# Transformer blocks with gated mixing, cross-attention, experts, sparse and differential attention

A Trainium2 kernel in Tile, and a series of changes to it. Each change is traced through the code, then its result is given.

The kernel runs two transformer blocks over 256 tokens held in two 128-row tiles `x`, which stay in SBUF as the residual stream. Most weights are loaded by DMA into a `raw` tile and split into `whi` and `wlo`, so a product is made of three matmuls that accumulate in one PSUM bank. ScalarE and VectorE read the banks out, apply norms, gates and softmax, and write the next operands. The `ada` chunks, which make the modulation vectors in the DRAM tile `mod`, are loaded and multiplied in small steps between the other work. Tile draws the order from the accesses to each tile and from the slots of each tag; generators run by `skewed`, `tick` and `drain` set the order of the code.

## The inputs

The reference program's inputs, by name, type and shape:

~~~text
x: float32 [1, 256, 1024]
mem: float32 [1, 256, 1024]
norm_mix_g: float32 [1, 1024]
w_in: float32 [1, 1024, 6144]
conv_a_w: float32 [1, 31, 512]
conv_a_b: float32 [1, 512]
ln_a_g: float32 [1, 512]
ln_a_b: float32 [1, 512]
w_a_out: float32 [1, 512, 1024]
w_pool_grp: float32 [1, 4, 128, 256]
pool_scale: float32 [1, 1024]
conv_c_w: float32 [1, 3, 512]
w_c_out: float32 [1, 512, 1024]
w_o: float32 [1, 1024, 1024]
norm_x_g: float32 [1, 1024]
norm_mem_g: float32 [1, 1024]
w_xq: float32 [1, 1024, 1024]
w_xkv: float32 [1, 1024, 2048]
w_xo: float32 [1, 1024, 1024]
norm_ffn_g: float32 [1, 1024]
w_rg: float32 [1, 1024, 4]
b_rg: float32 [1, 4]
w_re: float32 [1, 1024, 16]
b_re: float32 [1, 16]
w_e_gate: float32 [1, 16, 1024, 256]
w_e_up: float32 [1, 16, 1024, 256]
w_e_down: float32 [1, 16, 256, 1024]
norm_f_g: float32 [1024]
c_2: float32 [1, 1024]
positions_2: int32 [1, 256]
ln_mix_g_2: float32 [2, 1024]
ln_mlp_g_2: float32 [2, 1024]
w_ada_2: float32 [2, 1024, 6144]
b_ada_2: float32 [2, 6144]
w_mlp_in_2: float32 [2, 1024, 4096]
w_mlp_out_2: float32 [2, 4096, 1024]
nsa_w_in_2: float32 [1, 1024, 2608]
nsa_b_gate_2: float32 [1, 48]
nsa_q_gain_2: float32 [1, 64]
nsa_k_gain_2: float32 [1, 3, 64]
nsa_pe_k_2: float32 [1, 32, 64]
nsa_w_ck1_2: float32 [1, 2048, 128]
nsa_w_ck2_2: float32 [1, 128, 64]
nsa_pe_v_2: float32 [1, 32, 64]
nsa_w_cv1_2: float32 [1, 2048, 128]
nsa_w_cv2_2: float32 [1, 128, 64]
nsa_w_out_2: float32 [1, 1024, 1024]
diff_w_in_2: float32 [1, 1024, 3072]
diff_q_gain_2: float32 [1, 64]
diff_k_gain_2: float32 [1, 64]
diff_lq1_2: float32 [1, 64]
diff_lk1_2: float32 [1, 64]
diff_lq2_2: float32 [1, 64]
diff_lk2_2: float32 [1, 64]
diff_subln_g_2: float32 [1, 128]
diff_w_out_2: float32 [1, 1024, 1024]
~~~

## The kernel

This version passes the check below. Parts that the changes do not touch are left out, as marked.

~~~python
import math
from contextlib import ExitStack
import numpy as np
import concourse.bass as bass
import concourse.tile as tile
from concourse import mybir
from concourse._compat import with_exitstack
from concourse.masks import make_identity
F32 = mybir.dt.float32
F32R = mybir.dt.float32r
BF = mybir.dt.bfloat16
I32 = mybir.dt.int32
AF = mybir.ActivationFunctionType
OP = mybir.AluOpType
AX = mybir.AxisListType
P = 128
S = 256
D = 1024
KD = 8
CH = 1024
NS2 = 8
EPS = 1e-6
NEG = -1e30
NOSYNC = mybir.DependencyInfo(mybir.DependencyClass.NoSync, mybir.DependencyReason.DATA)
@with_exitstack
def two_blocks_kernel(ctx, tc, A, out, dbg=None):
    nc = tc.nc
    V, SC, G, T = nc.vector, nc.scalar, nc.gpsimd, nc.tensor
    cp = ctx.enter_context(tc.tile_pool(name="consts", bufs=1))
    wr = ctx.enter_context(tc.tile_pool(name="wraw", bufs=6))
    wh = ctx.enter_context(tc.tile_pool(name="whl", bufs=6))
    act = ctx.enter_context(tc.tile_pool(name="act", bufs=2))
    sm = ctx.enter_context(tc.tile_pool(name="small", bufs=4))
    pp = ctx.enter_context(tc.tile_pool(name="psum", bufs=8, space=bass.MemoryType.PSUM))
    dp = ctx.enter_context(tc.tile_pool(name="dram", bufs=1, space=bass.MemoryType.DRAM))
    def dump(name, aps):
        if dbg is not None and name in dbg:
            for dst, src in zip(dbg[name], aps):
                nc.sync.dma_start(dst, src)
    def bank(name="ps"):
        return pp.tile([P, 512], F32, tag="ps", name=name)
    def bcast_row(ap1d, n):
        return bass.AP(tensor=ap1d.tensor, offset=ap1d.offset, ap=[[0, P], [1, n]])
    fence = {}
    def behind(e, ins):
        if e in fence:
            tc.add_manual_dep(ins.ins, fence[e].ins.name, NOSYNC, reason="behind the norm")
        return ins
    def wload(parts, n):
        raw = wr.tile([P, CH], F32, tag="raw", name="raw")
        for view, src in parts:
            nc.sync.dma_start(view(raw), src)
        hi = wh.tile([P, CH], F32R, tag="whi", name="whi")
        lo = wh.tile([P, CH], F32R, tag="wlo", name="wlo")
        behind("A", SC.activation(hi[:, :n], raw[:, :n], AF.Copy))
        behind("V", V.tensor_tensor(lo[:, :n], raw[:, :n], hi[:, :n].bitcast(F32), op=OP.subtract))
        return hi, lo
    class wmat:
        def __init__(self, w2d, K, c0, cols, n=None):
            self.nk = min(K, CH // cols)
            self.src = (w2d, K, c0, cols)
            self.res = []
            self.load(n)
        def load(self, n=None):
            w2d, K, c0, cols = self.src
            nk = self.nk
            while len(self.res) < K and n != 0:
# ... lines 68 to 70 left out
                for k in range(nk):
                    self.res.append(tuple(w[:, k * cols:(k + 1) * cols] for w in hl))
                n = None if n is None else n - 1
            return self
        def __getitem__(self, k):
            return self.res[k]
    def mm_fm(ps, w, x, xk, c, first, last, ncol=P):
        (whi, wlo), (xh, xl) = w, x
        T.matmul(ps, whi[:, c:c + ncol], xh[:, xk, :], start=first, stop=False)
        T.matmul(ps, whi[:, c:c + ncol], xl[:, xk, :], start=False, stop=False)
        T.matmul(ps, wlo[:, c:c + ncol], xh[:, xk, :], start=False, stop=last)
    def mm_tm(ps, xT, xk, t0, w, first, last):
        xh, xl = xT
        T.matmul(ps, xh[:, xk, t0:t0 + P], w[0], start=first, stop=False)
        T.matmul(ps, xh[:, xk, t0:t0 + P], w[1], start=False, stop=False)
        T.matmul(ps, xl[:, xk, t0:t0 + P], w[0], start=False, stop=last)
    def fm_block(w2d, K, c0, x, w=None):
        w = w.load() if w else wmat(w2d, K, c0, 256)
        ps = bank("fm")
        for f in range(2):
            for k in range(K):
                mm_fm(ps[:, f * S:(f + 1) * S], w[k], x, k, f * P, k == 0, k == K - 1)
        tick()
        return ps.rearrange("p (f q) -> p f q", f=2)
    def tm_block(w2d, c0, xT, emit, cols=512, w=None):
        w = w.load() if w else wmat(w2d, KD, c0, cols)
        for t in range(2):
            ps = bank("tm")
            for k in range(KD):
                mm_tm(ps[:, :cols], xT, k, t * P, w[k], k == 0, k == KD - 1)
            tick()
            later(emit(t, ps))
    def act_pair(name="aT"):
        return (act.tile([P, KD, S], F32R, tag="aTh", name=name + "h"),
                act.tile([P, KD, S], F32R, tag="aTl", name=name + "l"))
    pending = []
    def later(gen):
        if next(gen, pending) is not pending:
            pending.append(gen)
    def tick():
        for gen in list(pending):
            if next(gen, pending) is pending:
                pending.remove(gen)
    def drain():
        while pending:
            tick()
    def skewed(gens, fill=None):
        live, gens, r = [], list(gens), 0
        while gens or live:
            if gens:
                live.insert(0, gens.pop(0))
            live = [g for g in live if next(g, live) is not live]
            if fill is not None:
                fill(r)
            r += 1
    def hilo(hi, lo, src):
        return {"A": SC.activation(hi, src, AF.Copy),
                "V": V.tensor_tensor(lo, src, hi.bitcast(F32), op=OP.subtract)}
    def inv_rms(ss, n, scale, tag, pool=None):
        pool = pool or sm
        if tag:
            h, y, t = (pool.tile([P, n], F32, tag=tag + c, name="ir_" + c) for c in "hyt")
        else:
            h, t = (v[:, :n] for v in [pool.tile([P, 2, S], F32, tag="sg", name="ir_ht", bufs=4)] for v in (v[:, 0], v[:, 1]))
            y = pool.tile([P, n], F32, name="ir_y")
# ... lines 136 to 142 left out
    HALVES = (slice(0, 512), slice(512, 1024))
    def warm_sqrt():
        w = sm.tile([P, 1], F32, tag="warm", name="warm")
        SC.activation(w, epsc, AF.Sqrt)
    def sum_sq(x, tag="ss"):
        junk = act.tile([P, 512], BF, tag="junk", name="junk", bufs=1)
        ss = sm.tile([P, 2], F32, tag=tag, name="ss")
        for c, cs in enumerate(HALVES):
            SC.activation(junk, x[:, cs], AF.Square, accum_out=ss[:, c:c + 1])
        return ss
    def row_rstd(ss, tag="r1"):
        v = sm.tile([P, 4], F32, tag=tag + "v", name="rv")
        V.tensor_scalar(v[:, 0:1], ss[:, 0:1], 1.0 / D, EPS, op0=OP.mult, op1=OP.add)
        V.tensor_scalar(v[:, 1:2], v[:, 0:1], -0.5, None, op0=OP.mult)
        SC.activation(v[:, 2:3], ss[:, 1:2], AF.Sqrt, bias=v[:, 0:1], scale=1.0 / D)
        V.tensor_scalar(v[:, 1:2], ss[:, 1:2], -0.5 / D, v[:, 1:2], op0=OP.mult, op1=OP.add)
        return newton(v, tag)
    def newton(v, tag):
        r = sm.tile([P, 1], F32, tag=tag, name="r")
        V.reciprocal(r, v[:, 2:3])
        V.scalar_tensor_tensor(v[:, 3:4], r, v[:, 1:2], r, op0=OP.mult, op1=OP.mult)
        V.scalar_tensor_tensor(r, v[:, 3:4], 1.5, r, op0=OP.add, op1=OP.mult)
        return r
    def norm_tm(x, gain, add=None, dst=None):
        u = dst if dst is not None else act.tile([P, D], F32, tag="hn", name="hn")
# ... lines 168 to 171 left out
        for c, cs in enumerate(HALVES):
            if add is not None:
                V.scalar_tensor_tensor(u[:, cs], u[:, cs], r, add[:, cs], op0=OP.mult, op1=OP.add)
            elif c == 0:
                V.tensor_scalar(u[:, cs], u[:, cs], r, None, op0=OP.mult)
            else:
                SC.activation(u[:, cs], u[:, cs], AF.Copy, scale=r)
        return u
    def norms(gain, add=None):
        hT = act_pair("hT")
        fence.clear()
        for t in range(2):
            last = to_fm(norm_tm(x[t], gain, add), hT, t)
        fence.update(last)
        return hT
    def to_fm(h, aT, t):
        hi, lo = aT
        for c in range(2):
            ps = bank()
            for j in range(4):
                T.transpose(ps[:, j * P:(j + 1) * P], h[:, (4 * c + j) * P:(4 * c + j + 1) * P], ident)
            last = hilo(hi[:, 4 * c:4 * c + 4, t * P:(t + 1) * P], lo[:, 4 * c:4 * c + 4, t * P:(t + 1) * P],
                        ps.rearrange("p (j q) -> p j q", j=4))
        return last
    def out_proj(aT, w2d, resid, gate=None):
        warm_sqrt()
        for n in range(2):
            cs = slice(512 * n, 512 * n + 512)
            def emit(t, ps):
                if gate is None:
                    V.tensor_tensor(resid[t][:, cs], ps, resid[t][:, cs], op=OP.add)
                else:
                    tmp = act.tile([P, 512], F32, tag="w2k", name="gtmp")
                    V.tensor_tensor(tmp, ps, gate[:, cs], op=OP.mult)
                    V.tensor_tensor(resid[t][:, cs], tmp, resid[t][:, cs], op=OP.add)
                yield
            tm_block(w2d, 512 * n, aT, emit)
    ident = cp.tile([P, P], F32, name="ident")
    make_identity(nc, ident)
    ones = cp.tile([P, P], F32, name="ones")
    V.memset(ones, 1.0)
    epsc = cp.tile([P, 1], F32, name="epsc")
    V.memset(epsc, EPS)
    x = [cp.tile([P, D], F32, name=f"x{t}") for t in range(2)]
    for t in range(2):
        nc.sync.dma_start(x[t], A["x"][0, t * P:(t + 1) * P, :])
    def bc(a, shape):
        return a.to_broadcast([P] + shape)
    identb = cp.tile([P, P], BF, name="identb")
    V.tensor_copy(identb, ident)
    jp = act.tile([P, P], F32, tag="w2k", name="jp")
    G.iota(jp, pattern=[[1, P]], base=0, channel_multiplier=-1, allow_small_or_imprecise_dtypes=True)
    cmask = cp.tile([P, 2, P], BF, name="cmask")
    for j in range(2):
        V.tensor_scalar(cmask[:, j, :], jp, 0.0, NEG, op0=OP.is_gt, op1=OP.mult)
    pos_i = cp.tile([P, 2], I32, name="pos_i")
    with nc.allow_non_contiguous_dma(reason="positions"):
        nc.sync.dma_start(pos_i, A["positions_2"][0].rearrange("(t p) -> p t", p=P))
    pos = cp.tile([P, 2], F32, name="pos")
    V.tensor_copy(pos, pos_i)
    inv = np.float32(500000.0) ** (-np.arange(0, 16, 2, dtype=np.float32) / np.float32(16))
    ang = cp.tile([P, 2, 8], F32, name="ang")
    for j in range(8):
        V.tensor_scalar(ang[:, :, j], pos, float(inv[j]), None, op0=OP.mult)
    MAGIC = 1.5 * 2.0 ** 23
    kk = cp.tile([P, 2, 8], F32, name="kk")
# ... lines 238 to 245 left out
    sin = cp.tile([P, 2, 8], F32, name="sin")
    cos = cp.tile([P, 2, 8], F32, name="cos")
# ... lines 248 to 253 left out
    mod = dp.tile([2, 6 * D], F32, name="mod")
    cond = cp.tile([P, KD], F32, name="cond")
    def load_cond():
        crow = act.tile([KD, P], F32, tag="w2k", name="crow")
        nc.sync.dma_start(crow, A["c_2"][0].rearrange("(k p) -> k p", p=P))
        ps = bank()
        T.transpose(ps[:, :KD], crow, ident[:KD, :KD])
        sg = sm.tile([P, KD], F32, tag="csg", name="csg", bufs=1)
        SC.activation(sg, ps[:, :KD], AF.Sigmoid)
        V.tensor_tensor(cond, ps[:, :KD], sg, op=OP.mult)
# ... lines 264 to 266 left out
    def ada_load(n=1, pool=None):
        for _ in range(n):
            if not ada_todo:
                return
            i, c0, kk = ada_todo.pop(0)
            src = A["w_ada_2"][i, kk * P:(kk + 1) * P, c0:c0 + 1536]
            if pool is None:
                r = []
                for u in range(2):
                    raw = wr.tile([P, CH], F32, tag="raw", name="rawa")
                    nc.sync.dma_start(raw[:, :768], src[:, 768 * u:768 * u + 768])
                    r += [raw[:, 0:384], raw[:, 384:768]]
            else:
                raw = pool.tile([P, 1536], F32, tag="ada", name="ada")
                nc.sync.dma_start(raw, src)
                r = [raw[:, 384 * j:384 * j + 384] for j in range(4)]
            ada_ready.append((i, c0, kk, r))
    def ada_mm(n=1):
        for _ in range(n):
            if not ada_ready:
                return
            i, c0, kk, r = ada_ready.pop(0)
            if kk == 0:
                ada_ps.append(bank("ada"))
            ps = ada_ps[-1]
            for j in range(4):
                T.matmul(ps[32 * j:32 * j + 32, :384], cond[:, kk:kk + 1].to_broadcast([P, 32]), r[j],
                         start=kk == 0, stop=kk == KD - 1, skip_group_check=True)
            if kk == KD - 1:
                bt = act.tile([P, 512], F32, tag="w2k", name="adb")
                G.memset(bt[:, :384], 0.0)
                for j in range(4):
                    nc.sync.dma_start(bt[32 * j:32 * j + 1, :384], A["b_ada_2"][i:i + 1, c0 + 384 * j:c0 + 384 * j + 384])
                V.tensor_tensor(bt[:, :384], ps[:, :384], bt[:, :384], op=OP.add)
                for j in range(4):
                    nc.sync.dma_start(mod[i:i + 1, c0 + 384 * j:c0 + 384 * j + 384], bt[32 * j:32 * j + 1, :384])
    def ada_step(n=1, pool=None):
        for _ in range(n):
            if not ada_ready:
                ada_load(1, pool)
            ada_mm(1)
    GB = [1]
    def gain_tile(ap1d, name="gb"):
        g = act.tile([P, D], F32, tag="gb", name=name, bufs=GB[0])
        nc.sync.dma_start(g, bcast_row(ap1d, D))
        return g
    with tc.tile_pool(name="kv", bufs=1) as kvp:
        kT = kvp.tile([P, KD, S], F32, name="kT")
        vM = kvp.tile([P, 2, D], F32, name="vM")
        wkv = A["w_xkv"][0]
        def xkv(aM):
            for c in range(4):
                ps = fm_block(wkv, KD, 256 * c, aM)
                SC.activation(kT[:, 2 * c:2 * c + 2, :], ps, AF.Copy)
            for n in range(2):
                def emit(t, ps):
                    SC.activation(vM[:, t, 512 * n:512 * n + 512], ps, AF.Copy)
                    yield
                tm_block(wkv, D + 512 * n, aM, emit)
# ... lines 326 to 331 left out
        with tc.tile_pool(name="mix", bufs=1) as mx:
            chv = mx.tile([P, 4, 40], F32, name="chv")
            rows = mx.tile([37, 512], F32, tag="sg", name="rows", bufs=4)
# ... lines 335 to 342 left out
            psrow = mx.tile([KD, P], F32, tag="sg", name="psrow", bufs=4)
# ... lines 344 to 346 left out
            pscol = mx.tile([P, KD], F32, name="pscol")
            V.tensor_copy(pscol, ps[:, :KD])
            icnt = mx.tile([P, 4, 16], F32, name="icnt")
# ... lines 350 to 354 left out
            def big(name, n):
                return mx.tile([P, 4, n], F32, tag="t4", name=name, bufs=4)
            def proj(c, w=None):
                return fm_block(win, KD, 256 * c, hT, w)
            apad = big("apad", S + 30)
            V.memset(apad[:, :, 0:30], 0.0)
            acv = mx.tile([P, 4, S], F32, name="acv")
            def conv(c):
                n = 0
                for j in range(31):
                    for f in (2 * c, 2 * c + 1):
                        if j == 0:
                            V.tensor_scalar(acv[:, f, :], apad[:, f, 0:S], chv[:, f, 0:1], chv[:, f, 31:32],
                                            op0=OP.mult, op1=OP.add)
                        else:
                            V.scalar_tensor_tensor(acv[:, f, :], apad[:, f, j:j + S], chv[:, f, j:j + 1],
                                                   acv[:, f, :], op0=OP.mult, op1=OP.add)
# ... lines 372 to 374 left out
            for c in range(2):
                pv = proj(c, None if c else w0)
                pg = proj(2 + c)
                sg = mx.tile([P, 2, S], F32, tag="sg", name="sg", bufs=4)
                SC.activation(sg, pg, AF.Sigmoid)
                V.tensor_tensor(apad[:, 2 * c:2 * c + 2, 30:30 + S], pv, sg, op=OP.mult)
                if c == 0:
                    aM = act_pair("memT")
                    gm = gain_tile(A["norm_mem_g"][0])
                    for t in range(2):
                        m = act.tile([P, D], F32, tag="hn", name="memx")
# ... lines 386 to 391 left out
            cT = (mx.tile([P, 4, S], F32R, tag="acTh", name="cTh"), mx.tile([P, 4, S], F32R, tag="acTl", name="cTl"))
            for c in range(2):
                px = proj(6 + c)
                sg = mx.tile([P, 2, S], F32, tag="sg", name="cx", bufs=4)
# ... lines 396 to 398 left out
                cv = mx.tile([P, 2, S], F32, tag="sg", name="cv", bufs=4)
# ... lines 400 to 421 left out
            pT = (mx.tile([P, 4, S], F32R, name="pTh"), mx.tile([P, 4, S], F32R, name="pTl"))
# ... lines 423 to 428 left out
            def conv_norm():
                onesc = mx.tile([P, P], F32, tag="sg", name="onesc", bufs=4)
# ... lines 431 to 450 left out
                aT.extend(mx.tile([P, 4, S], F32R, tag="acT" + c, name="aL" + c) for c in "hl")
                hilo(*aT, acv)
            mf = mx.tile([P, KD, S], F32, name="mf")
            for o in range(4):
                g1 = proj(16 + o)
                s1 = mx.tile([P, 2, S], F32, tag="sg", name="s1", bufs=4)
                SC.activation(s1, g1, AF.Sigmoid)
                wp = wmat(A["w_pool_grp"][0, o], 1, 0, 256)
                ps = bank()
                for f in range(2):
                    mm_fm(ps[:, f * S:(f + 1) * S], wp[0], pT, o, f * P, True, True)
                mo = mf[:, 2 * o:2 * o + 2, :]
                for f in range(2):
                    V.scalar_tensor_tensor(mf[:, 2 * o + f, :], ps[:, f * S:(f + 1) * S],
                                           pscol[:, 2 * o + f:2 * o + f + 1], s1[:, f, :],
                                           op0=OP.mult, op1=OP.mult)
                g2 = proj(20 + o)
                s2 = mx.tile([P, 2, S], F32, tag="sg", name="s2", bufs=4)
                SC.activation(s2, g2, AF.Sigmoid)
                ps = fm_block(A["w_c_out"][0], 4, 256 * o, cT)
                V.tensor_tensor(s2, ps, s2, op=OP.mult)
                V.tensor_tensor(mo, mo, s2, op=OP.add)
                if o == 2:
                    drain()
# ... lines 475 to 477 left out
            for o in range(2):
                s0 = mx.tile([P, 2, S], F32, tag="sg", name="s0", bufs=4)
                SC.activation(s0, proj(12 + o), AF.Sigmoid)
                s0s.append(s0)
            drain()
            for o in range(4):
                if o >= 2:
                    s0 = mx.tile([P, 2, S], F32, tag="sg", name="s0", bufs=4)
                    SC.activation(s0, proj(12 + o), AF.Sigmoid)
                    s0s.append(s0)
                s0 = s0s[o]
                ps = fm_block(A["w_a_out"][0], 4, 256 * o, aT)
                mo = mf[:, 2 * o:2 * o + 2, :]
                V.tensor_tensor(s0, ps, s0, op=OP.mult)
                V.tensor_tensor(mo, mo, s0, op=OP.add)
                hilo(mT[0][:, 2 * o:2 * o + 2, :], mT[1][:, 2 * o:2 * o + 2, :], mo)
        with tc.tile_pool(name="xa", bufs=2) as xp, tc.tile_pool(name="ad", bufs=7) as ad:
            out_proj(mT, A["w_o"][0], x)
            dump("x1", x)
            ada_load(6, ad)
            g = gain_tile(A["norm_x_g"][0])
            wq = wmat(A["w_xq"][0], KD, 0, 256)
            hT = norms(g)
            ada_mm(6)
            ada_load(7, ad)
            oT = act_pair("oT")
            scale = 256 ** -0.5
            def head(h):
                ps = fm_block(A["w_xq"][0], KD, 256 * h, hT, None if h else wq)
                qT = xp.tile([P, 2, S], F32, name="qT")
                SC.activation(qT, ps, AF.Copy)
# ... lines 509 to 514 left out
                mxs = sm.tile([P, 2], F32, tag="xm", name="xm")
                V.reduce_max(mxs, ps.rearrange("p (t m) -> p t m", t=2), axis=AX.X)
                nb = sm.tile([P, 2], F32, tag="xnb", name="xnb")
                V.tensor_scalar(nb, mxs, -scale, None, op0=OP.mult)
                E = xp.tile([P, 2, S], F32, name="E")
                se = sm.tile([P, 2], F32, tag="xse", name="xse")
# ... lines 521 to 523 left out
                rs = sm.tile([P, 2], F32, tag="xrs", name="xrs")
# ... lines 525 to 532 left out
                ET = xp.tile([P, 2, S], F32, name="ET")
# ... lines 534 to 546 left out
    bp = ctx.enter_context(tc.tile_pool(name="b2", bufs=1))
    def adaln_vecs(i, j, ln):
        g = gain_tile(ln)
        mA, mB, mG = (bp.tile([P, D], F32, tag=nm, name=nm) for nm in ("modA", "modB", "modG"))
        for v, r in ((mA, 3 * j + 1), (mB, 3 * j), (mG, 3 * j + 2)):
            nc.sync.dma_start(v, mod[i:i + 1, r * D:(r + 1) * D].to_broadcast([P, D]))
        V.scalar_tensor_tensor(mA, mA, 1.0, g, op0=OP.add, op1=OP.mult)
        return mA, mB, mG
    def row64(ap1d, name, n=64):
        r = bp.tile([P, n], F32, name=name)
        nc.sync.dma_start(r, bcast_row(ap1d, n))
        return r
    def head_rstd(pool, src, n, dim, tag):
        sq = pool.tile([P, n, dim], F32, tag="s2", name="hsq", bufs=NS2)
        SC.activation(sq, src, AF.Square)
        ss = sm.tile([P, n], F32, tag=tag + "ss", name="hss")
        V.reduce_sum(ss, sq, axis=AX.X)
        return inv_rms(ss, n, 1.0 / dim, tag)
    def head_norm(pool, dst, src, n, gain, tag):
        r = head_rstd(pool, src, n, 64, tag)
        V.tensor_tensor(dst, src, bc(r.unsqueeze(2), [n, 64]), op=OP.mult)
        V.tensor_tensor(dst, dst, gain, op=OP.mult)
    def rope(pool, dst, src, t, n):
        cb = bc(cos[:, t, :].unsqueeze(1), [n, 8])
        sb = bc(sin[:, t, :].unsqueeze(1), [n, 8])
        x1, x2 = src[:, :, 0:8], src[:, :, 8:16]
        u = [pool.tile([P, n, 8], F32, tag=f"ro{n}{j}", name="ro") for j in range(4)]
        V.tensor_tensor(u[0], x1, cb, op=OP.mult)
        V.tensor_tensor(u[1], x2, sb, op=OP.mult)
        V.tensor_tensor(u[2], x2, cb, op=OP.mult)
        V.tensor_tensor(u[3], x1, sb, op=OP.mult)
        V.tensor_tensor(dst[:, :, 0:8], u[0], u[1], op=OP.subtract)
        V.tensor_tensor(dst[:, :, 8:16], u[2], u[3], op=OP.add)
    with tc.tile_pool(name="moe", bufs=1) as mp:
        ada_step(3)
        g = gain_tile(A["norm_ffn_g"][0])
        wrt = mp.tile([P, KD, 20], F32, name="wrt")
        with nc.allow_non_contiguous_dma(reason="router weights"):
            nc.sync.dma_start(wrt[:, :, 0:4], A["w_rg"][0].rearrange("(k p) c -> p k c", p=P))
            nc.sync.dma_start(wrt[:, :, 4:20], A["w_re"][0].rearrange("(k p) c -> p k c", p=P))
        wrth = mp.tile([P, KD, 20], F32R, name="wrth")
        wrtl = mp.tile([P, KD, 20], F32R, name="wrtl")
        hilo(wrth, wrtl, wrt)
        brt = mp.tile([P, 20], F32, name="brt")
        nc.sync.dma_start(brt[:, 0:4], bcast_row(A["b_rg"][0], 4))
        nc.sync.dma_start(brt[:, 4:20], bcast_row(A["b_re"][0], 16))
        w4 = mp.tile([P, 4], F32, name="w4")
        b128 = mp.tile([P, 4], F32, name="b128")
# ... lines 595 to 597 left out
        tri = mp.tile([P, P], F32, name="tri")
        G.affine_select(out=tri, in_=ones, pattern=[[1, P]], compare_op=OP.is_gt, fill=0.0, base=0,
                        channel_multiplier=-1)
        slot_i = mp.tile([P, 512], F32, name="slot_i")
        G.iota(slot_i, pattern=[[1, 512]], base=0, channel_multiplier=0, allow_small_or_imprecise_dtypes=True)
        hT = act_pair("hT")
        hM = (mp.tile([P, 2, D], F32R, name="hMh"), mp.tile([P, 2, D], F32R, name="hMl"))
        pl = bank("logits")
        fence.clear()
        for t in range(2):
            h = norm_tm(x[t], g)
# ... lines 609 to 612 left out
        def st(shape, name):
            return mp.tile([P] + shape, F32, name=name)
        L = st([2, 20], "L")
        V.tensor_tensor(L, pl[:, :40].rearrange("p (t c) -> p t c", t=2), bc(brt.unsqueeze(1), [2, 20]), op=OP.add)
        lg = L[:, :, 0:4]
        def first_max(l, nm):
            m = st([2], nm + "m")
            V.reduce_max(m, l, axis=AX.X)
            oh = st([2, 4], nm + "o")
            V.tensor_tensor(oh, l, bc(m.unsqueeze(2), [2, 4]), op=OP.is_equal)
            V.tensor_tensor(oh, oh, bc(w4.unsqueeze(1), [2, 4]), op=OP.mult)
            r = st([2], nm + "r")
            V.reduce_max(r, oh, axis=AX.X)
            V.tensor_tensor(oh, oh, bc(r.unsqueeze(2), [2, 4]), op=OP.is_equal)
            return m, oh
# ... lines 628 to 633 left out
        T.matmul(pr[:, 8:12], ones, goh[:, 1, :], start=False, stop=True)
        rk = st([2, 4], "rk")
        V.tensor_tensor(rk, pr[:, 0:8].rearrange("p (t g) -> p t g", t=2), goh, op=OP.mult)
        rnk = st([2], "rnk")
        V.reduce_sum(rnk, rk, axis=AX.X)
        V.tensor_tensor(rk, goh, bc(b128.unsqueeze(1), [2, 4]), op=OP.mult)
        slot = st([2], "slot")
        V.reduce_sum(slot, rk, axis=AX.X)
        V.tensor_tensor(slot, slot, rnk, op=OP.add)
        okm = st([2], "okm")
        V.tensor_scalar(okm, rnk, 128.0, None, op0=OP.is_lt)
        cmax = st([1], "cmax")
        V.reduce_max(cmax, pr[:, 8:12], axis=AX.X)
        over = mp.tile([P, 1], I32, name="over")
        V.tensor_scalar(over, cmax, 128.0, None, op0=OP.is_gt)
        def gating():
            dg = st([2, 4], "dg")
            V.tensor_tensor(dg, lg, bc(gm_.unsqueeze(2), [2, 4]), op=OP.subtract)
            SC.activation(dg, dg, AF.Exp)
            gs = st([2], "gs")
            V.reduce_sum(gs, dg, axis=AX.X)
            gv = st([2], "gv")
            V.reciprocal(gv, gs)
            le = st([2, 4, 4], "le")
            for t in range(2):
                V.tensor_tensor(le[:, t], L[:, t, 4:20].rearrange("p (g j) -> p g j", g=4),
                                bc(goh[:, t, :].unsqueeze(2), [4, 4]), op=OP.mult)
            ls = st([2, 4], "ls")
            for t in range(2):
                V.reduce_sum(ls[:, t, :], le[:, t].rearrange("p g j -> p j g"), axis=AX.X)
# ... lines 664 to 667 left out
            SC.activation(m2, m2, AF.Exp)
            dn = st([2], "dn")
            V.tensor_scalar(dn, m2, 1.0, None, op0=OP.add)
            V.reciprocal(dn, dn)
# ... lines 672 to 678 left out
        def moe_pass(o1=None):
            Pm = mp.tile([P, 2, 512], F32R, tag="Pm", name="Pm")
# ... lines 681 to 704 left out
            gsl = mp.tile([P, 16], F32, tag="gsl", name="gsl")
            V.tensor_copy(gsl, ps[:, :16])
            PT = mp.tile([P, 4, S], F32R, tag="PT", name="PT")
# ... lines 708 to 714 left out
            gather(1)
            py = {}
            def expert(E):
                gi, e = divmod(E, 4)
                xT = xg[gi // 2]
                s0 = (gi % 2) * P
                wgu = []
                for kc in range(4):
# ... lines 723 to 730 left out
                for k in range(8):
                    mm_tm(ps, xT, k, s0, wgu[k], k == 0, k == 7)
                sg = mp.tile([P, 256], F32, tag="sg", name="sg", bufs=2)
                SC.activation(sg, ps[:, 0:256], AF.Sigmoid)
# ... lines 735 to 740 left out
                aT = (mp.tile([P, 2, P], F32R, tag="eah", name="eah", bufs=2),
                      mp.tile([P, 2, P], F32R, tag="eal", name="eal", bufs=2))
# ... lines 743 to 745 left out
                if e == 0:
                    py[gi] = [bank("py") for _ in range(2)]
                for k in range(2):
                    for n in range(2):
                        mm_tm(py[gi][n], aT, k, 0, tuple(w[:, 512 * n:512 * n + 512] for w in wd[k]),
                              e == 0 and k == 0, e == 3 and k == 1)
                if e < 3:
                    return
                y = (mp.tile([P, D], F32R, tag="yh", name="yh"), mp.tile([P, D], F32R, tag="yl", name="yl"))
                for n in range(2):
                    cs = slice(512 * n, 512 * n + 512)
                    hilo(y[0][:, cs], y[1][:, cs], py[gi][n])
                yield
                for t in range(2):
# ... lines 760 to 775 left out
        dump("x3", x)
    fence.clear()
    mA, mB, mG = adaln0
    hT = act_pair("hT")
    for t in range(2):
        u = act.tile([P, D], F32, tag="hn", name="u")
# ... lines 782 to 786 left out
        v = sm.tile([P, 4], F32, tag="r2v", name="rv2")
# ... lines 788 to 792 left out
        rr = sm.tile([P, 1], F32, tag="rr", name="rr")
        V.tensor_tensor(rr, r1, r2, op=OP.mult)
        V.tensor_scalar(x[t], u, r1, None, op0=OP.mult)
        for cs in HALVES:
            V.scalar_tensor_tensor(u[:, cs], u[:, cs], rr, mA[:, cs], op0=OP.mult, op1=OP.mult)
            V.tensor_tensor(u[:, cs], u[:, cs], mB[:, cs], op=OP.add)
        last = to_fm(u, hT, t)
    fence.update(last)
    wc = wmat(A["nsa_w_in_2"][0], KD, 1024, 512)
    dump("x4", x)
    def cmp_weights(w1, half):
        raw = wr.tile([P, CH], F32, tag="raw", name="rawc")
        r3 = raw.rearrange("p (k c) -> p k c", k=8)
        nc.sync.dma_start(r3, A[w1][0, half * 1024:half * 1024 + 1024, :].rearrange("(k p) c -> p k c", p=P))
        return r3
    w = A["nsa_w_in_2"][0]
    with ExitStack() as st2:
        npl = st2.enter_context(tc.tile_pool(name="nsa", bufs=1))
        nw = st2.enter_context(tc.tile_pool(name="nsw", bufs=2))
        cl = st2.enter_context(tc.tile_pool(name="cmp", bufs=1))
        if True:
# ... lines 814 to 816 left out
            kTd = npl.tile([P, 4, 2, 2, P], F32, name="kTd")
            vTM = npl.tile([P, 2, 2, 4, 64], F32, name="vTM")
            qT = npl.tile([P, 8, S], F32, name="qT")
            qrT = npl.tile([P, 8, S], F32, name="qrT")
            gates = npl.tile([P, 2, 16, 3], F32, name="gates")
            Bk = npl.tile([P, 4, 32], F32, name="Bk")
            Vc = npl.tile([P, 4, P], F32, name="Vc")
            def kv_block(s, c0):
                def emit_k(t, ps):
                    kk_ = nw.tile([P, 4, 64], F32, tag="s2", name="kk", bufs=NS2)
                    SC.activation(kk_, ps[:, 0:256].rearrange("p (g d) -> p g d", g=4), AF.Copy)
                    SC.activation(vTM[:, t, s], ps[:, 256:512].rearrange("p (g d) -> p g d", g=4), AF.Copy)
                    kd2 = nw.tile([P, 4, 2, 64], F32, tag="s2", name="kd2", bufs=NS2)
# ... lines 830 to 840 left out
            def q_block(n):
                def emit_q(t, ps):
                    qn = nw.tile([P, 8, 64], F32, tag="s2", name="qn", bufs=NS2)
                    qr = nw.tile([P, 8, 64], F32, tag="s2", name="qr", bufs=NS2)
# ... lines 845 to 858 left out
            def gate_block():
                wg = wmat(w, KD, 2560, 48)
                for t in range(2):
                    ps = bank()
                    for k in range(KD):
                        mm_tm(ps[:, :48], hT, k, t * P, wg[k], k == 0, k == KD - 1)
                    V.tensor_tensor(gates[:, t].rearrange("p h c -> p (h c)"), ps[:, :48], bgate, op=OP.add)
                    SC.activation(gates[:, t], gates[:, t], AF.Sigmoid)
                    tick()
            if True:
                Z = act.tile([P, 2, 1056], F32, tag="aTh", name="Z")
                for kv, pe in enumerate(("nsa_pe_k_2", "nsa_pe_v_2")):
                    per = act.tile([16, P], F32, tag="w2k", name="per")
# ... lines 872 to 876 left out
                def emit_c(t, ps):
                    d2s = []
                    for kv in range(2):
                        d2 = nw.tile([P, 4, 2, 64], F32, tag="s2", name="d2", bufs=NS2)
# ... lines 881 to 885 left out
                    for kv in range(2):
# ... lines 887 to 891 left out
                        if t == 0:
                            SC.activation(Zg[64:128, kv, :, 0:127], z3[64:128, :, 1:128], AF.Copy)
                        else:
                            SC.activation(Zg[64:128, kv, :, 127:255], z3[64:128], AF.Copy)
                def compress():
                    hid = cl.tile([P, 2, 4, 16], F32, name="hid")
                    V.memset(hid, 0.0)
                    pecol = cl.tile([P, 2], F32, name="pecol")
                    w2 = cl.tile([P, 2, 64], F32, name="w2")
                    nc.sync.dma_start(w2[:, 0, :], A["nsa_w_ck2_2"][0])
                    nc.sync.dma_start(w2[:, 1, :], A["nsa_w_cv2_2"][0])
                    for kv, w1 in enumerate(("nsa_w_ck1_2", "nsa_w_cv1_2")):
                        pc = bank("cmp")
                        for half in range(2):
                            r3 = cmp_weights(w1, half)
# ... lines 907 to 911 left out
                        sg = nw.tile([P, 64], F32, tag="csg", name="csg")
# ... lines 913 to 921 left out
                    kc = cl.tile([64, 64], F32, name="kc")
                    SC.activation(kc, ps[:64, :64], AF.Copy)
                    sq = nw.tile([64, 64], F32, tag="s2", bufs=NS2, name="csq")
                    css = cl.tile([64, 1], F32, name="css")
                    SC.activation(sq, kc, AF.Square, accum_out=css)
                    ct = cl.tile([64, 3], F32, name="ct")
# ... lines 928 to 934 left out
                    kd = nw.tile([64, 2, 64], F32, tag="s2", bufs=NS2, name="kd")
# ... lines 936 to 944 left out
                    hv = nw.tile([P, 4, 4, 32], F32, tag="s2", bufs=NS2, name="hv")
# ... lines 946 to 961 left out
            PcT = npl.tile([P, 4, S], F32, name="PcT")
            def cmp_probs(t):
                al = nw.tile([P, 16], F32, tag="al", name="al")
                G.iota(al, pattern=[[16, 16]], base=31 - t * P, channel_multiplier=-1,
                       allow_small_or_imprecise_dtypes=True)
                mb = nw.tile([P, 16], F32, tag="mb", name="mb")
# ... lines 968 to 973 left out
                Sc = nw.tile([P, 16, 32], F32, tag="s2", bufs=NS2, name="Sc")
# ... lines 975 to 978 left out
                m = nw.tile([P, 16], F32, tag="cm", name="cm")
# ... lines 980 to 999 left out
            tick()
            ada_step(4)
            oT = act_pair("oT")
            po = {}
            def att(p_, t):
                gi = p_ // 2
                b0 = 64 * (p_ % 2)
                n = (t + 1) * 256
                ss = [bank("s0"), bank("s1")]
                for hp in range(2):
                    d0 = 64 * hp
# ... lines 1011 to 1015 left out
                m = sm.tile([P, 2, 2], F32, tag="am", name="am")
# ... lines 1017 to 1019 left out
                if t == 0:
                    E0 = nw.tile([P, 2, 2, 1, P], F32, tag="s2", bufs=NS2, name="E0")
                    E = [E0[:, 0], E0[:, 1]]
                else:
                    E = [nw.tile([P, 2, 2, P], F32, tag="s2", bufs=NS2, name="E") for _ in range(2)]
                se = sm.tile([P, 2, 2], F32, tag="ase", name="ase")
# ... lines 1026 to 1036 left out
                if t == 0:
                    groups = [[(hp, s, 0) for hp in range(2) for s in range(2)]]
                else:
                    groups = [[(hp, s, a) for s in range(2) for a in range(2)] for hp in range(2)]
                PT = {}
                for g, tiles in enumerate(groups):
# ... lines 1043 to 1045 left out
                    pt = nw.tile([P, 4, P], F32, tag="s2", bufs=NS2, name="PT")
                    z3 = pz.rearrange("p (j q) -> p j q", j=4)
                    if g == 0:
                        V.tensor_copy(pt, z3)
                    else:
                        SC.activation(pt, z3, AF.Copy)
                    for j, key in enumerate(tiles):
# ... lines 1053 to 1066 left out
            def fill(r):
                tick()
                ada_step()
            skewed([att(p_, t) for p_ in range(8) for t in range(2)], fill)
            drain()
    ada_load(3)
    out_proj(oT, A["nsa_w_out_2"][0], x, mG)
    dump("x5", x)
    def mlp(i):
        mA, mB, mG = adaln_vecs(i, 1, A["ln_mlp_g_2"][i])
        w0 = wmat(A["w_mlp_in_2"][i], KD, 0, 256)
        hT = norms(mA, mB)
        ada_mm(8)
        w1, w2_ = A["w_mlp_in_2"][i], A["w_mlp_out_2"][i]
        with tc.tile_pool(name="mlp", bufs=3) as mq, tc.tile_pool(name="ad2", bufs=6) as ad:
            po = [bank("mo") for _ in range(4)]
            def up(j):
                ps = fm_block(w1, KD, 256 * j, hT, None if j else w0)
                r = mq.tile([P, 2, S], F32, tag="r", name="r")
                SC.activation(r, ps, AF.Relu)
                SC.activation(r, r, AF.Square)
                u = (mq.tile([P, 2, S], F32R, tag="uh", name="uh"), mq.tile([P, 2, S], F32R, tag="ul", name="ul"))
                hilo(u[0], u[1], r)
                return u
            def down(*ju):
                ws = [(j, u, wmat(w2_[256 * j:256 * j + 256, :], 2, 0, 1024)) for j, u in ju]
                for t in range(2):
                    for j, u, w in ws:
                        for k in range(2):
                            for n in range(2):
                                mm_tm(po[2 * t + n], u, k, t * P, tuple(v[:, 512 * n:512 * n + 512] for v in w[k]),
                                      j == 0 and k == 0, j == 15 and k == 1)
                    if ju[-1][0] == 15:
                        for n in range(2):
                            cs = slice(512 * n, 512 * n + 512)
                            tmp = act.tile([P, 512], F32, tag="w2k", name="gtmp")
                            V.tensor_tensor(tmp, po[2 * t + n], mG[:, cs], op=OP.mult)
                            V.tensor_tensor(x[t][:, cs], tmp, x[t][:, cs], op=OP.add)
            us = {0: up(0)}
            for j in range(1, 16):
                us[j] = up(j)
                if j < 15:
                    down((j - 1, us[j - 1]))
                if i == 0 and (len(ada_todo) > 16):
                    ada_step(1, ad)
                if i == 0 and j == 12:
                    ada_load(6, ad)
                if j == 14:
                    warm_sqrt()
            down((14, us[14]), (15, us[15]))
    mlp(0)
    dump("x6", x)
    mA, mB, mG = adaln_vecs(1, 0, A["ln_mix_g_2"][1])
    wk0 = wmat(A["diff_w_in_2"][0], KD, 1024, 512, 2)
    hT = norms(mA, mB)
    ada_mm(8)
    lam_init = 0.8 - 0.6 * math.exp(-0.3 * (2 - 1))
    with tc.tile_pool(name="dif", bufs=1) as npl, tc.tile_pool(name="dfw", bufs=2) as nw:
        lv = npl.tile([P, 4, 64], F32, name="lv")
# ... lines 1126 to 1128 left out
        slg = npl.tile([P, 1], F32, name="slg")
# ... lines 1130 to 1132 left out
        lm = npl.tile([P, 2], F32, name="lm")
        for j in range(2):
            V.tensor_tensor(lv[:, 2 * j, :], lv[:, 2 * j, :], lv[:, 2 * j + 1, :], op=OP.mult)
            V.reduce_sum(lm[:, j:j + 1], lv[:, 2 * j, :], axis=AX.X)
        SC.activation(lm, lm, AF.Exp)
        nlam = npl.tile([P, 1], F32, name="nlam")
        V.tensor_tensor(nlam, lm[:, 1:2], lm[:, 0:1], op=OP.subtract)
        V.tensor_scalar(nlam, nlam, -lam_init, None, op0=OP.add)
        w = A["diff_w_in_2"][0]
        qT = npl.tile([P, 8, S], F32, name="dqT")
        kT = npl.tile([P, 8, S], F32, name="dkT")
        vM = npl.tile([P, 2, D], F32, name="dvM")
        def qk_block(nm, dst, c0, n):
            def emit_q(t, ps):
                qn = nw.tile([P, 8, 64], F32, tag="s2", bufs=NS2, name="qn")
                SC.activation(qn, ps.rearrange("p (h d) -> p h d", h=8), AF.Copy)
                head_norm(nw, qn, qn, 8, bc(dg[nm].unsqueeze(1), [8, 64]), "qr")
# ... lines 1150 to 1156 left out
                SC.activation(dst[:, 4 * n:4 * n + 4, t * P:(t + 1) * P],
                              pz.rearrange("p (j q) -> p j q", j=4), AF.Copy)
            tm_block(w, c0 + 512 * n, hT, emit_q, w=wk0 if nm == "k" and n == 0 else None)
        for n in range(2):
            qk_block("k", kT, 1024, n)
            qk_block("q", qT, 0, n)
        for n in range(2):
            def emit_v(t, ps):
                SC.activation(vM[:, t, 512 * n:512 * n + 512], ps, AF.Copy)
                yield
# ... lines 1167 to 1170 left out
        def finish(h2):
            o3 = po[h2].rearrange("p (b d) -> p b d", b=4)
            r = head_rstd(nw, o3, 4, 128, "sr")
            on = nw.tile([P, 4, P], F32, tag="s2", bufs=NS2, name="on")
# ... lines 1175 to 1185 left out
        def head(h):
            h2, hh = divmod(h, 2)
            ss = [bank("s0"), bank("s1")]
            for t in range(2):
                for c in range(2):
# ... lines 1191 to 1196 left out
            m = sm.tile([P, 2, 2], F32, tag="am", name="am")
# ... lines 1198 to 1201 left out
            E = [nw.tile([P, 2, (t + 1) * P], F32, tag="s2", bufs=NS2, name="E") for t in range(2)]
            se = sm.tile([P, 2, 2], F32, tag="ase", name="ase")
# ... lines 1204 to 1218 left out
            aT = nw.tile([P, 3, P], F32, tag="s2", bufs=NS2, name="aT")
# ... lines 1220 to 1228 left out
        def fill(r):
            tick()
            ada_step()
        skewed([head(h) for h in range(8)], fill)
        ada_step(64)
        drain()
    out_proj(oT, A["diff_w_out_2"][0], x, mG)
    dump("x7", x)
    mlp(1)
    for t in range(2):
        nc.sync.dma_start(out[0, t * P:(t + 1) * P, :], x[t])
_INS = ['x', 'mem', 'norm_mix_g', 'w_in', 'conv_a_w', 'conv_a_b', 'ln_a_g', 'ln_a_b', 'w_a_out', 'w_pool_grp',
        'pool_scale', 'conv_c_w', 'w_c_out', 'w_o', 'norm_x_g', 'norm_mem_g', 'w_xq', 'w_xkv', 'w_xo', 'norm_ffn_g',
        'w_rg', 'b_rg', 'w_re', 'b_re', 'w_e_gate', 'w_e_up', 'w_e_down', 'norm_f_g', 'c_2', 'positions_2',
        'ln_mix_g_2', 'ln_mlp_g_2', 'w_ada_2', 'b_ada_2', 'w_mlp_in_2', 'w_mlp_out_2', 'nsa_w_in_2', 'nsa_b_gate_2',
        'nsa_q_gain_2', 'nsa_k_gain_2', 'nsa_pe_k_2', 'nsa_w_ck1_2', 'nsa_w_ck2_2', 'nsa_pe_v_2', 'nsa_w_cv1_2',
        'nsa_w_cv2_2', 'nsa_w_out_2', 'diff_w_in_2', 'diff_q_gain_2', 'diff_k_gain_2', 'diff_lq1_2', 'diff_lk1_2',
        'diff_lq2_2', 'diff_lk2_2', 'diff_subln_g_2', 'diff_w_out_2']
def kernel(**inputs):
# ... lines 1248 to 1251 left out
    for name in _INS:
        a = np.ascontiguousarray(inputs[name])
        arrays[f"in_{name}_dram"] = a
        aps[name] = nc.dram_tensor(f"in_{name}_dram", a.shape, mybir.dt.from_np(a.dtype), kind="ExternalInput").ap()
    out = nc.dram_tensor("out_0_dram", (1, S, D), F32, kind="ExternalOutput").ap()
# ... lines 1257 to 1261 left out
~~~

## The check

Each version is built for the chip and then run in the instruction-level simulator with its race detector on. The run must end, and the outputs must be finite and agree with the reference within bounds. A version can fail by a data race (a PSUM bank conflict among them), a semaphore race, a deadlock, NaN or inf, wrong values, a read of memory that it has not written, or a refusal by the build. The simulator fills memory that was never written with NaN and refuses most reads of bytes that still belong to an earlier tile. Tile gives a tile its slot at its first write; tiles of one tag take their slots in the order in which the code first writes them, while other ready work may be reordered; a deadlock over slots is found when the kernel is built.

## Change 1, to the kernel above

This one passes the check and is taken as given; some later changes start from it.

~~~diff
--- before.py
+++ after.py
@@ -31,14 +31,31 @@
     wh = ctx.enter_context(tc.tile_pool(name="whl", bufs=6))
     act = ctx.enter_context(tc.tile_pool(name="act", bufs=2))
     sm = ctx.enter_context(tc.tile_pool(name="small", bufs=4))
-    pp = ctx.enter_context(tc.tile_pool(name="psum", bufs=8, space=bass.MemoryType.PSUM))
     dp = ctx.enter_context(tc.tile_pool(name="dram", bufs=1, space=bass.MemoryType.DRAM))
     def dump(name, aps):
         if dbg is not None and name in dbg:
             for dst, src in zip(dbg[name], aps):
                 nc.sync.dma_start(dst, src)
-    def bank(name="ps"):
-        return pp.tile([P, 512], F32, tag="ps", name=name)
+    pa = ctx.enter_context(tc.tile_pool(name="psum_ada", bufs=1, space=bass.MemoryType.PSUM))
+    psum = {}
+    KIND = {"fm": "mm", "tm": "mm", "s0": "mm", "s1": "mm", "gu": "mm", "logits": "mm", "cmp": "mm",
+            "ada": "ada", "o": "acc", "mo": "acc", "py": "acc"}
+    def phase(**n):
+        end_phase()
+        psum["st"] = ExitStack()
+        psum["pool"] = psum["st"].enter_context(tc.tile_pool(name="psum", bufs=1, space=bass.MemoryType.PSUM))
+        psum["n"] = n
+    def end_phase():
+        if psum:
+            psum["st"].close()
+            psum.clear()
+    def bank(name="ax"):
+        tag = KIND.get(name, "ax")
+        if tag == "ada":
+            return pa.tile([P, 512], F32, name=name)
+        if tag not in psum["n"]:
+            tag = "mm"
+        return psum["pool"].tile([P, 512], F32, tag=tag, name=name, bufs=psum["n"][tag])
     def bcast_row(ap1d, n):
         return bass.AP(tensor=ap1d.tensor, offset=ap1d.offset, ap=[[0, P], [1, n]])
     fence = {}
@@ -206,6 +223,7 @@
                     V.tensor_tensor(resid[t][:, cs], tmp, resid[t][:, cs], op=OP.add)
                 yield
             tm_block(w2d, 512 * n, aT, emit)
+    phase(mm=4, ax=3)
     ident = cp.tile([P, P], F32, name="ident")
     make_identity(nc, ident)
     ones = cp.tile([P, P], F32, name="ones")
@@ -491,6 +509,7 @@
                 V.tensor_tensor(s0, ps, s0, op=OP.mult)
                 V.tensor_tensor(mo, mo, s0, op=OP.add)
                 hilo(mT[0][:, 2 * o:2 * o + 2, :], mT[1][:, 2 * o:2 * o + 2, :], mo)
+        phase(mm=4, ax=3)
         with tc.tile_pool(name="xa", bufs=2) as xp, tc.tile_pool(name="ad", bufs=7) as ad:
             out_proj(mT, A["w_o"][0], x)
             dump("x1", x)
@@ -579,6 +598,7 @@
         V.tensor_tensor(dst[:, :, 8:16], u[2], u[3], op=OP.add)
     with tc.tile_pool(name="moe", bufs=1) as mp:
         ada_step(3)
+        phase(mm=2, ax=3, acc=2)
         g = gain_tile(A["norm_ffn_g"][0])
         wrt = mp.tile([P, KD, 20], F32, name="wrt")
         with nc.allow_non_contiguous_dma(reason="router weights"):
@@ -800,6 +820,7 @@
     fence.update(last)
     wc = wmat(A["nsa_w_in_2"][0], KD, 1024, 512)
     dump("x4", x)
+    phase(mm=4, ax=2, acc=1)
     def cmp_weights(w1, half):
         raw = wr.tile([P, CH], F32, tag="raw", name="rawc")
         r3 = raw.rearrange("p (k c) -> p k c", k=8)
@@ -1079,6 +1100,7 @@
         ada_mm(8)
         w1, w2_ = A["w_mlp_in_2"][i], A["w_mlp_out_2"][i]
         with tc.tile_pool(name="mlp", bufs=3) as mq, tc.tile_pool(name="ad2", bufs=6) as ad:
+            phase(mm=3, acc=4)
             po = [bank("mo") for _ in range(4)]
             def up(j):
                 ps = fm_block(w1, KD, 256 * j, hT, None if j else w0)
@@ -1138,6 +1160,7 @@
         nlam = npl.tile([P, 1], F32, name="nlam")
         V.tensor_tensor(nlam, lm[:, 1:2], lm[:, 0:1], op=OP.subtract)
         V.tensor_scalar(nlam, nlam, -lam_init, None, op0=OP.add)
+        phase(mm=4, ax=2, acc=1)
         w = A["diff_w_in_2"][0]
         qT = npl.tile([P, 8, S], F32, name="dqT")
         kT = npl.tile([P, 8, S], F32, name="dkT")
@@ -1235,6 +1258,7 @@
     out_proj(oT, A["diff_w_out_2"][0], x, mG)
     dump("x7", x)
     mlp(1)
+    end_phase()
     for t in range(2):
         nc.sync.dma_start(out[0, t * P:(t + 1) * P, :], x[t])
 _INS = ['x', 'mem', 'norm_mix_g', 'w_in', 'conv_a_w', 'conv_a_b', 'ln_a_g', 'ln_a_b', 'w_a_out', 'w_pool_grp',
~~~

## Change 2, on top of change 1

~~~diff
--- before.py
+++ after.py
@@ -51,8 +51,6 @@
             psum.clear()
     def bank(name="ax"):
         tag = KIND.get(name, "ax")
-        if tag == "ada":
-            return pa.tile([P, 512], F32, name=name)
         if tag not in psum["n"]:
             tag = "mm"
         return psum["pool"].tile([P, 512], F32, tag=tag, name=name, bufs=psum["n"][tag])
~~~

The change removes the branch of `bank` that served `ada` tiles from `pa`, so they come from the current phase's pool under tag `mm`. Two things are to be checked: whether every `ada` accumulation group begins and is read out within one phase, and whether each phase's `mm` count has room for an open `ada` bank beside its other `mm` tiles.

`mod` has 2 rows of 6144 columns, and a group gives 1536 of them from eight values of `kk`: 64 chunks, eight groups. In `mlp(0)` the guard `len(ada_todo) > 16` ends the steps at 48, six whole groups. `ada_load(6, ad)` adds six, and `ada_mm(8)` after `norms` finds only these: `kk` 0 to 5 of group seven, in an `mm` bank of `phase(mm=3, acc=4)`. Then `phase(mm=4, ax=2, acc=1)` closes that pool with `kk` 6 and 7 outstanding.

Seven new banks cannot stand beside seven old ones in eight, so the new pool takes over the old banks and waits for that tile. The matmuls of `qk_block("k", kT, 1024, n)` at `n` 0 wait and keep four `whi` slots; the `q` block's first two fill all six. Its last two `raw` tiles and the next block's four fill the six `raw` slots. `fill` loads `kk` 6 into tag `raw`, behind these, so the circle is closed.

The `mm` count is not at fault: the only `ada` bank taken from the `mm` banks of `phase(mm=3, acc=4)`, that of group seven, is opened after the last `fm`.

Verdict: it deadlocks.

Result: the version deadlocked.

~~~text
DeadlockException: Deadlock detected!
Tile whi_11471 (needed by I-11473, InstActivation from kernel.py::70) is waiting for a slot of tag 'whi' (without tag= or offset=, a tile's tag is its name) of pool 'whl' (bufs=6); all of that tag's slots are held by whi_11206, whi_11212, whi_11343, whi_11349, whi_11459, whi_11465.
Tile raw_11737 (needed by I-11738, InstDMACopy from kernel.py::67) is waiting for a slot of tag 'raw' (without tag= or offset=, a tile's tag is its name) of pool 'wraw' (bufs=6); all of that tag's slots are held by raw_11469, raw_11475, raw_11597, raw_11603, raw_11609, raw_11615.
If the tiles on a line above must be live at the same time, raise bufs= for their tag or give some of them another tag.
  line 1279, in kernel: with tile.TileContext(nc, schedule_with_timeline_sim=True) as tc:
~~~

## Change 3, to the kernel above

~~~diff
--- before.py
+++ after.py
@@ -1110,7 +1110,7 @@
                 if i == 0 and (len(ada_todo) > 16):
                     ada_step(1, ad)
                 if i == 0 and j == 12:
-                    ada_load(6, ad)
+                    ada_load(8, ad)
                 if j == 14:
                     warm_sqrt()
             down((14, us[14]), (15, us[15]))
~~~

The change raises from six to eight the number of ada chunks that `mlp(0)` loads from pool `ad2` at `j == 12`. Two things are to be checked: whether the `ada_mm(8)` after `mlp(0)` reads every loaded chunk before its bytes pass to another tile, and whether the six `ad2` slots can serve eight chunks given where their reads stand.

`ada_mm(8)` after `hT = norms(mA, mB)` pops the eight chunks that `ada_load(8, ad)` put into `ada_ready`, and each pop issues four `T.matmul` calls on the chunk's `r[j]`. Tile frees a slot only after every access to its tile, so a chunk keeps its 6 KiB until its four matmuls are done. The `with` of `ad2` has ended in the code by then, and its bytes pass on under the same rule. All eight reads stand before the pools `dif` and `dfw` are opened, so no read needs a tile of a later pool.

The pool `ad2` has six slots for tag `ada`. Chunks one to six fill them; the DMA of chunk seven needs the slot of chunk one, and that of chunk eight the slot of chunk two. The matmuls of chunk one need `cond`, the chunk and a PSUM bank. The remaining `up` and `down` calls and `norms` take no slot of `ad2`, and their `raw` loads are ready work, which Tile may put ahead of the two loads that wait. So the two waiting loads hold up no reader: chunk one is multiplied, its slot is freed, chunk seven lands, and its matmuls follow.

Verdict: it passes the check.

Result: the version passed the check.

## Change 4, on top of change 1

This one passes the check and is taken as given; later changes start from it.

~~~diff
--- before.py
+++ after.py
@@ -1100,7 +1100,7 @@
         ada_mm(8)
         w1, w2_ = A["w_mlp_in_2"][i], A["w_mlp_out_2"][i]
         with tc.tile_pool(name="mlp", bufs=3) as mq, tc.tile_pool(name="ad2", bufs=6) as ad:
-            phase(mm=3, acc=4)
+            phase(mm=3, acc=4, ada=1)
             po = [bank("mo") for _ in range(4)]
             def up(j):
                 ps = fm_block(w1, KD, 256 * j, hT, None if j else w0)
@@ -1160,7 +1160,7 @@
         nlam = npl.tile([P, 1], F32, name="nlam")
         V.tensor_tensor(nlam, lm[:, 1:2], lm[:, 0:1], op=OP.subtract)
         V.tensor_scalar(nlam, nlam, -lam_init, None, op0=OP.add)
-        phase(mm=4, ax=2, acc=1)
+        phase(mm=4, ax=2, acc=1, ada=1)
         w = A["diff_w_in_2"][0]
         qT = npl.tile([P, 8, S], F32, name="dqT")
         kT = npl.tile([P, 8, S], F32, name="dkT")
~~~

## Change 5, on top of change 4

~~~diff
--- before.py
+++ after.py
@@ -36,7 +36,6 @@
         if dbg is not None and name in dbg:
             for dst, src in zip(dbg[name], aps):
                 nc.sync.dma_start(dst, src)
-    pa = ctx.enter_context(tc.tile_pool(name="psum_ada", bufs=1, space=bass.MemoryType.PSUM))
     psum = {}
     KIND = {"fm": "mm", "tm": "mm", "s0": "mm", "s1": "mm", "gu": "mm", "logits": "mm", "cmp": "mm",
             "ada": "ada", "o": "acc", "mo": "acc", "py": "acc"}
@@ -51,8 +50,6 @@
             psum.clear()
     def bank(name="ax"):
         tag = KIND.get(name, "ax")
-        if tag == "ada":
-            return pa.tile([P, 512], F32, name=name)
         if tag not in psum["n"]:
             tag = "mm"
         return psum["pool"].tile([P, 512], F32, tag=tag, name=name, bufs=psum["n"][tag])
@@ -223,7 +220,7 @@
                     V.tensor_tensor(resid[t][:, cs], tmp, resid[t][:, cs], op=OP.add)
                 yield
             tm_block(w2d, 512 * n, aT, emit)
-    phase(mm=4, ax=3)
+    phase(mm=5, ax=3)
     ident = cp.tile([P, P], F32, name="ident")
     make_identity(nc, ident)
     ones = cp.tile([P, P], F32, name="ones")
@@ -509,7 +506,7 @@
                 V.tensor_tensor(s0, ps, s0, op=OP.mult)
                 V.tensor_tensor(mo, mo, s0, op=OP.add)
                 hilo(mT[0][:, 2 * o:2 * o + 2, :], mT[1][:, 2 * o:2 * o + 2, :], mo)
-        phase(mm=4, ax=3)
+        phase(mm=4, ax=3, ada=1)
         with tc.tile_pool(name="xa", bufs=2) as xp, tc.tile_pool(name="ad", bufs=7) as ad:
             out_proj(mT, A["w_o"][0], x)
             dump("x1", x)
@@ -598,7 +595,7 @@
         V.tensor_tensor(dst[:, :, 8:16], u[2], u[3], op=OP.add)
     with tc.tile_pool(name="moe", bufs=1) as mp:
         ada_step(3)
-        phase(mm=2, ax=3, acc=2)
+        phase(mm=3, ax=3, acc=2)
         g = gain_tile(A["norm_ffn_g"][0])
         wrt = mp.tile([P, KD, 20], F32, name="wrt")
         with nc.allow_non_contiguous_dma(reason="router weights"):
@@ -820,7 +817,7 @@
     fence.update(last)
     wc = wmat(A["nsa_w_in_2"][0], KD, 1024, 512)
     dump("x4", x)
-    phase(mm=4, ax=2, acc=1)
+    phase(mm=4, ax=2, acc=1, ada=1)
     def cmp_weights(w1, half):
         raw = wr.tile([P, CH], F32, tag="raw", name="rawc")
         r3 = raw.rearrange("p (k c) -> p k c", k=8)
~~~

The change drops `pa` and serves `ada` tiles from the current phase's pool, with bank counts adjusted in four `phase` calls. Two things are to be checked: whether each phase's counts fit eight banks and cover the tiles it holds at once, and whether no `ada` group in `ada_ps` is between its first and last `kk` when `phase()` closes the pool.

The counts add up to 5 + 3, 4 + 3 + 1, 3 + 3 + 2 and 4 + 2 + 1 + 1, and the calls in `mlp` and the differential block to 3 + 4 + 1 and 4 + 2 + 1 + 1: eight banks each. `po` has its four `acc` banks and `py[gi]` its two. A phase without an `ada` entry sends such a tile to `mm`. The counts fit.

In `mlp(0)` the steps guarded by `len(ada_todo) > 16` stop with 48 of the 2 x 4 x 8 = 64 chunks taken, a group boundary. `ada_load(6, ad)` adds six, and `ada_mm(8)` multiplies just these, `kk` 0 to 5. The `phase` call that follows closes the pool while `ada_ps[-1]` still lacks `kk` 6 and 7.

The new pool needs all eight banks, so it waits for that tile. The first `k` block's matmuls therefore keep four `whi` slots, and the `q` block's first two weights take the rest of six. Two `raw` tiles of `q` and four of the next `k` block fill tag `raw`. `fill` calls `ada_step()`, whose chunk `kk` 6 needs `raw` slots behind them, so the group never ends.

Verdict: it deadlocks.

Result: the version deadlocked.

~~~text
DeadlockException: Deadlock detected!
Tile whi_11468 (needed by I-11470, InstActivation from kernel.py::69) is waiting for a slot of tag 'whi' (without tag= or offset=, a tile's tag is its name) of pool 'whl' (bufs=6); all of that tag's slots are held by whi_11203, whi_11209, whi_11340, whi_11346, whi_11456, whi_11462.
Tile raw_11734 (needed by I-11735, InstDMACopy from kernel.py::66) is waiting for a slot of tag 'raw' (without tag= or offset=, a tile's tag is its name) of pool 'wraw' (bufs=6); all of that tag's slots are held by raw_11466, raw_11472, raw_11594, raw_11600, raw_11606, raw_11612.
If the tiles on a line above must be live at the same time, raise bufs= for their tag or give some of them another tag.
  line 1278, in kernel: with tile.TileContext(nc, schedule_with_timeline_sim=True) as tc:
~~~
